# A change to a kernel

A Trainium2 kernel in Tile for eight cores. Each change is traced through the code before it is run; then its result is given, and at the end why.

## The inputs

From the reference program:

~~~python
D_MODEL = 2048
BATCH = 1
SEQ = 128
DEPTH = 2
DEC_BATCH = 1
DEC_SEQ = 128
PAST_LEN = 128
GRID_W = 64
A_WIDTH = 1024
A_HEADS = 8
A_DK = A_WIDTH // A_HEADS
A_DV = A_WIDTH // A_HEADS
B_WIDTH = 1024
B_GROUPS = 4
B_CHUNK = 128
C_GROUPS = 4
SCAN_CHUNK = 64
D_FF = 5632
CONV_W = 3
N_HGRN_LAYERS = (DEPTH + 1) // 2
IN_WIDTH_0 = 5 * A_WIDTH + 2 * B_WIDTH
IN_SPLITS = (A_WIDTH, 2 * A_WIDTH, 3 * A_WIDTH, 4 * A_WIDTH, 5 * A_WIDTH, 5 * A_WIDTH + B_WIDTH)
EPS = 1e-6
kernel_name = 'hybrid_hgrn2_gmlp_fnet_convffn_diffusion_step'
_first_inputs = setup_float32
_narrow_inputs = setup_float32
~~~

The reference program's inputs, by name, type and shape, before any split over the cores:

~~~text
x_prompt: bfloat16 [1, 128, 2048]
x_sample: bfloat16 [1, 128, 2048]
state_l0_hgrn: bfloat16 [1, 2, 8, 128, 128]
c: bfloat16 [1, 2048]
c_ctx: bfloat16 [2048]
mod_w_0: bfloat16 [2048, 12288]
mod_b_0: bfloat16 [12288]
norm1_0: bfloat16 [2048]
w_in_0: bfloat16 [2048, 7168]
hgrn_lb: bfloat16 [2, 2, 1024]
hgrn_gnorm_0: bfloat16 [128]
gmlp_vnorm_0: bfloat16 [1024]
gmlp_ws_0: bfloat16 [4, 128, 128]
gmlp_bs_0: bfloat16 [4, 128]
w_out_0: bfloat16 [2048, 2048]
norm2_0: bfloat16 [2048]
ffn_up_0: bfloat16 [2048, 11264]
ffn_conv_w_0: bfloat16 [3, 11264]
ffn_conv_b_0: bfloat16 [11264]
ffn_down_0: bfloat16 [5632, 2048]
mod_w_1: bfloat16 [2048, 12288]
mod_b_1: bfloat16 [12288]
norm1_1: bfloat16 [2048]
w_out_1: bfloat16 [2048, 2048]
norm2_1: bfloat16 [2048]
ffn_up_1: bfloat16 [2048, 11264]
ffn_conv_w_1: bfloat16 [3, 11264]
ffn_conv_b_1: bfloat16 [11264]
ffn_down_1: bfloat16 [5632, 2048]
final_norm: bfloat16 [2048]
~~~

## The kernel

This version passes the check below.

~~~python
import numpy as np
import ml_dtypes
from concourse import mybir
import concourse.bass as bass
BF = mybir.dt.bfloat16
F = mybir.dt.float32
U16 = mybir.dt.uint16
AF = mybir.ActivationFunctionType
ALU = mybir.AluOpType
EPS = 1e-6
GROUPS = [list(range(8))]
def input_shard_spec():
    return {}
def _tables():
    f = np.arange(512, dtype=np.float64)
    ang = 2 * np.pi * np.outer(f, f) / 512.0
    cc, ss = np.cos(ang) / 16.0, np.sin(ang) / 16.0
    dd = np.stack([np.concatenate([cc[:, h * 256:(h + 1) * 256], ss[:, h * 256:(h + 1) * 256]], axis=1) for h in range(2)])
    n = np.arange(128, dtype=np.float64)
    an = 2 * np.pi * np.outer(n, n) / 128.0
    sq = np.concatenate([np.cos(an) / 16.0, -np.sin(an) / 16.0], axis=1)
    j = np.arange(128)[:, None] % 64
    i = np.arange(64)[None, :]
    mf = (j <= i).astype(np.float32)
    mb = (j >= i).astype(np.float32)
    pm = np.zeros((8, 8), np.float32)
    for r in range(8):
        pm[r, (r // 2) * 2:(r // 2) * 2 + 2] = 1.0
    b = ml_dtypes.bfloat16
    return dd.astype(b), np.concatenate([sq, np.eye(128), mf, mb], axis=1).astype(b), pm
def kernel(tc, ins, outs):
    nc = tc.nc
    v, s, g, pe, sp = nc.vector, nc.scalar, nc.gpsimd, nc.tensor, nc.sync
    dft_np, const_np, pm_np = _tables()
    dft_d = nc.inline_tensor(dft_np, "dft_tab")
    const_d = nc.inline_tensor(const_np, "const_tab")
    pm_d = nc.inline_tensor(pm_np, "pair_tab")
    W2 = 4
    pid = sp.partition_id()
    vpid = v.partition_id()
    spid = s.partition_id()
    NG = 4
    from contextlib import ExitStack
    with ExitStack() as st:
        cp = st.enter_context(tc.sbuf_pool(name="cp", bufs=1))
        wp = st.enter_context(tc.sbuf_pool(name="wp", bufs=10))
        k1 = st.enter_context(tc.sbuf_pool(name="k1", bufs=1))
        kr = st.enter_context(tc.sbuf_pool(name="kr", bufs=2))
        pa = st.enter_context(tc.psum_pool(name="pa", bufs=4))
        pb = st.enter_context(tc.psum_pool(name="pb", bufs=4))
        sa = st.enter_context(ExitStack())
        ka = sa.enter_context(tc.sbuf_pool(name="ka", bufs=1))
        kp = sa.enter_context(tc.sbuf_pool(name="kpa", bufs=2))
        hist, wp2 = [], []
        def throttle(ins, n):
            hist.append((ins, n))
            room, j = 1200000, len(hist) - 1
            while j >= 0 and room >= hist[j][1]:
                room -= hist[j][1]
                j -= 1
            if j >= 0:
                tc.add_manual_dep(ins.ins, hist[j][0].ins.name, mybir.DependencyInfo(mybir.DependencyClass.Sync, mybir.DependencyReason.DATA), reason="dma depth")
        def wtile(side=False):
            if side:
                return wp2[0].tile([128, 4096], BF, name="v", tag="v")
            return wp.tile([128, 4096], BF, name="w", tag="w")
        def psA():
            return pa.tile([128, 512], F, name="acc", tag="acc")
        def psS():
            return pb.tile([128, 512], F, name="sm", tag="sm")
        def psT():
            return pb.tile([128, 1024], BF, name="smt", tag="sm")
        def bc_mid(ap, n):
            return ap.unsqueeze(1).to_broadcast([ap.shape[0], n, ap.shape[1]])
        ones = cp.tile([128, 1], BF, name="ones")
        v.memset(ones[:], 1.0)
        onesb = cp.tile([128, 128], BF, name="onesb")
        v.memset(onesb[:], 1.0)
        onesf = cp.tile([128, 128], F, name="onesf")
        v.memset(onesf[:], 1.0)
        mhalf = cp.tile([128, 1], F, name="mhalf")
        v.memset(mhalf[:], -0.5)
        identf = cp.tile([128, 128], F, name="identf")
        rst = cp.tile([128, 4, 33], F, name="rst")
        v.memset(rst[:], 0.0)
        v.memset(rst[:, :, 0:1], 1.0)
        fx = [ka.tile([128, 2, 4, 33], F, name=f"fx{t}") for t in range(2)]
        for t in range(2):
            v.memset(fx[t][:, 0, :, 32:33], 0.0)
            v.memset(fx[t][:, 1, :, 0:1], 0.0)
        rowsE = cp.tile([128, 128], BF, name="rowsE")
        rowsA = cp.tile([128, 128], BF, name="rowsA")
        rowsB = cp.tile([128, 128], BF, name="rowsB")
        g.memset(rowsE[:], 0.0)
        g.memset(rowsA[:], 0.0)
        g.memset(rowsB[:], 0.0)
        sct = [cp.tile([128, 2, 64], BF, name=f"sct{t}") for t in range(2)]
        vz = [cp.tile([128, 2, 128], BF, name=f"vz{t}") for t in range(2)]
        msg = [ka.tile([128, 8, 128], BF, name=f"msg{t}") for t in range(2)]
        for t in range(2):
            g.memset(msg[t][:], 0.0)
            g.memset(sct[t][:], 0.0)
            g.memset(vz[t][:], 0.0)
        wd5 = cp.tile([128, 2048], BF, name="wd5")
        g.memset(wd5[64:128, :], 0.0)
        act_ = [cp.tile([128, 6, 128], BF, name=f"act{t}") for t in range(2)]
        for t in range(2):
            g.memset(act_[t][64:128, 5, :], 0.0)
        small = []
        def load(out, in_):
            throttle(sp.dma_start(out=out, in_=in_), 2 * int(np.prod(out.shape)))
            if small:
                o, i = small.pop(0)
                sp.dma_start(out=o, in_=i)
        craw = cp.tile([128, 2, 16], BF, name="craw")
        sp.dma_start(out=craw[:, 0, :], in_=ins["c_ctx"][:].rearrange("(p k) -> p k", k=16))
        sp.dma_start(out=craw[:, 1, :], in_=ins["c"][0, :].rearrange("(p k) -> p k", k=16))
        xin = [ins["x_prompt"][0], ins["x_sample"][0]]
        xo = [cp.tile([128, 256], BF, name=f"xo{t}") for t in range(2)]
        for t in range(2):
            sp.dma_start(out=xo[t][:], in_=xin[t][:, bass.ds(pid * 256, 256)])
        consts = cp.tile([128, 512], BF, name="consts")
        sp.dma_start(out=consts[:], in_=const_d[:, :])
        v.tensor_copy(identf[:], consts[:, 256:384])
        seqC, seqS = consts[:, 0:128], consts[:, 128:256]
        ident = consts[:, 256:384]
        modw = [ins["mod_w_0"], ins["mod_w_1"]]
        def load_mod(l, j, side=False):
            w = wtile(side)
            wv = w[:].rearrange("p (k c) -> p k c", c=256)
            src = modw[l][:, bass.ds(pid * 256 + j * 2048, 256)].rearrange("(p k) c -> p k c", k=16)
            for h in range(NG):
                n = 16 // NG
                load(wv[:, n * h:n * h + n, :], src[:, n * h:n * h + n, :])
            return wv
        wm_sc = load_mod(0, 1)
        sp.dma_start(out=rowsE[0:12, :], in_=ins["mod_b_0"][:].rearrange("(j c) -> j c", j=6)[:, bass.ds(pid * 256, 256)].rearrange("j (a c) -> j a c", a=2))
        sp.dma_start(out=rowsE[12:14, :], in_=ins["norm1_0"][bass.ds(pid * 256, 256)].rearrange("(a c) -> a c", a=2))
        wm_sh = load_mod(0, 0)
        def row(tile, r0, src, n):
            small.append((tile[r0:r0 + n, :], src))
        row(rowsA, 34, ins["hgrn_lb"][:, :, bass.ds(pid * 128, 128)], 4)
        row(rowsA, 38, ins["hgrn_gnorm_0"][:].unsqueeze(0), 1)
        row(rowsA, 39, ins["gmlp_vnorm_0"][bass.ds(pid * 128, 128)].unsqueeze(0), 1)
        wsr = cp.tile([128, 128], BF, name="wsr")
        small.append((wsr[:], ins["gmlp_ws_0"][bass.ds(pid // 2, 1), :, :].rearrange("a p q -> (a p) q")))
        bsB = cp.tile([128, 128], BF, name="bsB")
        small.append((bsB[:], ins["gmlp_bs_0"][bass.ds(pid // 2, 1), :].to_broadcast([128, 128])))
        pm = cp.tile([128, 8], F, name="pm")
        small.append((pm[:], pm_d[bass.ds(pid, 1), :].to_broadcast([128, 8])))
        st0 = cp.tile([128, 2, 128], BF, name="st0")
        small.append((st0[:], ins["state_l0_hgrn"][0, :, bass.ds(pid, 1), :, :].rearrange("d a k v -> k (d a) v")))
        for i, nm in enumerate(["norm2_0", "norm1_1", "norm2_1", "final_norm"]):
            row(rowsA, 26 + 2 * i, ins[nm][bass.ds(pid * 256, 256)].rearrange("(a c) -> a c", a=2), 2)
        row(rowsA, 12, ins["mod_b_1"][:].rearrange("(j c) -> j c", j=6)[:, bass.ds(pid * 256, 256)].rearrange("j (a c) -> j a c", a=2), 12)
        for l in range(2):
            cw, cb = ins[f"ffn_conv_w_{l}"], ins[f"ffn_conv_b_{l}"]
            b0 = 44 * l
            for h in range(2):
                o = 5632 * h
                row(rowsB, b0 + 15 * h, cw[:, bass.ds(pid * 704 + o, 640)].rearrange("t (i c) -> t i c", c=128), 15)
                row(rowsB, b0 + 33 + 5 * h, cb[bass.ds(pid * 704 + o, 640)].rearrange("(i c) -> i c", c=128), 5)
                small.append((rowsB[b0 + 30:b0 + 33, 64 * h:64 * h + 64], cw[:, bass.ds(pid * 704 + o + 640, 64)]))
                small.append((rowsB[b0 + 43:b0 + 44, 64 * h:64 * h + 64], cb[bass.ds(pid * 704 + o + 640, 64)].unsqueeze(0)))
        vdst = [k1.tile([128, 8, 1], F, name=f"vdst{t}") for t in range(2)]
        adst = [[k1.tile([128, 2080], BF, name=f"adst{t}{i}") for i in range(3)] for t in range(2)]
        stdst = k1.tile([128, 8, 256], BF, name="stdst")
        allo = [stdst[:]] + [x[:] for x in vdst + adst[0] + adst[1]]
        cc = st.enter_context(tc.collective(replica_groups=GROUPS, shared_outs=allo, sems=29))
        semi = [0]
        def slots(tile, n):
            return tile[:, 0:8 * n].rearrange("p (r f) -> p r f", f=n)
        def bcast(dst, src, repeat=None, rearrange=None):
            sem = cc.sems[semi[0]]
            semi[0] += 1
            inc = cc.remote_dma_broadcast_einops(dst, src, remote_sem=sem, repeat=repeat, rearrange=rearrange)
            cc.wait_inc(sem, inc, acquire=[dst])
        def rsqrt(out, in_, scale):
            v.tensor_scalar(out, in_, scale, EPS, op0=ALU.mult, op1=ALU.add)
            g.tensor_tensor(out, out, mhalf[:], op=ALU.pow)
        sc = cp.tile([128, 2, 16], BF, name="sc")
        s.activation(sc[:], craw[:], AF.Silu)
        def columns(rt, nm):
            p = psT()
            pe.transpose(p[:, 0:128], rt[:], ident)
            c = cp.tile([128, 128], F, name=nm)
            v.tensor_copy(c[:], p[:, 0:128])
            return c
        colE = columns(rowsE, "colE")
        modv = [cp.tile([128, 12, 2], F, name=f"modv{l}") for l in range(2)]
        svec = [[cp.tile([128, 2, 2], F, name=f"svec{l}{i}") for i in range(2)] for l in range(2)]
        pay = [[[cp.tile([128, 260], BF, name=f"pay{t}{l}{i}") for i in range(2)] for l in range(2)] for t in range(2)]
        def mod_mm(l, j, wv):
            p = psS()
            for ct in range(2):
                for k in range(16):
                    pe.matmul(p[:, 2 * ct:2 * ct + 2], wv[:, k, ct * 128:(ct + 1) * 128], sc[:, :, k], start=k == 0, stop=k == 15)
            mb = colE[:, 2 * j:2 * j + 2] if l == 0 else colA[:, 12 + 2 * j:14 + 2 * j]
            mv = modv[l][:, 2 * j:2 * j + 2, :]
            v.tensor_tensor(mv, p[:, 0:4].rearrange("p (a b) -> p a b", b=2), mb.unsqueeze(2).to_broadcast([128, 2, 2]), op=ALU.add)
            if j in (1, 4):
                i = j // 4
                nw = colE[:, 12:14] if l + i == 0 else colA[:, 24 + 4 * l + 2 * i:26 + 4 * l + 2 * i]
                v.scalar_tensor_tensor(svec[l][i][:], mv, 1.0, nw.unsqueeze(2).to_broadcast([128, 2, 2]), op0=ALU.add, op1=ALU.mult)
            if j in (0, 3):
                for t in range(2):
                    v.tensor_copy(pay[t][l][j // 3][:, 0:258].rearrange("p (a b) -> p a b", b=129)[:, :, 128], mv[:, :, t])
        mod_mm(0, 1, wm_sc)
        mod_mm(0, 0, wm_sh)
        def residual(l, j, t, p, x, xn=None, cts=(0, 1)):
            if xn is None:
                xn = kr.tile([128, 2, 128], F, name="xr", tag=f"xr{t}", bufs=2)
            for ct in cts:
                v.scalar_tensor_tensor(xn[:, ct, :], p[:, ct * 128:(ct + 1) * 128], modv[l][:, 2 * j + ct, t:t + 1], x[:, ct, :], op0=ALU.mult, op1=ALU.add)
            return xn
        def squares(x, sqx=None, cts=(0, 1)):
            if sqx is None:
                sqx = kr.tile([128, 2, 128], BF, name="sqx", tag="sqx", bufs=3)
            s.activation(sqx[:, cts[0]:cts[-1] + 1, :], x[:, cts[0]:cts[-1] + 1, :], AF.Square)
            return sqx
        def send_ss(sqx, out):
            pss = psS()
            for ct in range(2):
                pe.matmul(pss[:, 0:1], sqx[:, ct, :], ones[:], start=ct == 0, stop=ct == 1)
            v.tensor_copy(out[:, 0:1], pss[:, 0:1])
            v.tensor_tensor(out[:, 1:2], pss[:, 0:1], out[:, 0:1], op=ALU.subtract)
        def payload(l, i, t, x, sqx=None, cts=(0, 1)):
            pl = pay[t][l][i]
            sqx = squares(x, sqx, cts)
            for ct in cts:
                v.tensor_scalar(pl[:, ct * 129:ct * 129 + 128], x[:, ct, :], svec[l][i][:, ct, t:t + 1], None, op0=ALU.mult)
            return sqx
        def send(l, i, t, sqx, dst):
            pl = pay[t][l][i]
            send_ss(sqx, pl[:, 258:260])
            bcast(slots(dst, 260), pl[:], repeat="R p f -> S p R f")
        def row_scale(dst, n):
            rq = kr.tile([128, 1], F, name="rq", tag="rq")
            v.reduce_sum(rq[:], slots(dst, n)[:, :, n - 2:n], axis=mybir.AxisListType.XY)
            rsqrt(rq[:], rq[:], 1.0 / 2048)
            return rq
        def hx_tile(dst, k, n=129):
            return slots(dst, 260)[:, k // 2, (k % 2) * 129:(k % 2) * 129 + n]
        def scales(dst):
            rq = row_scale(dst, 260)
            dg = kr.tile([128, 128], F, name="dg", tag="dg")
            v.tensor_scalar(dg[:], identf[:], rq[:], None, op0=ALU.mult)
            pr = psS()
            pe.matmul(pr[:, 0:128], onesf[:], dg[:], start=True, stop=True)
            rb = kr.tile([128, 128], F, name="rb", tag="rb")
            s.copy(rb[:], pr[:, 0:128])
            return rb
        x0T = []
        for t in range(2):
            p = psT()
            for k in range(2):
                pe.transpose(p[:, k * 128:(k + 1) * 128], xo[t][:, k * 128:(k + 1) * 128], ident)
            x0 = cp.tile([128, 2, 128], F, name=f"x0T{t}")
            v.tensor_copy(x0[:].rearrange("p a b -> p (a b)"), p[:, 0:256])
            x0T.append(x0)
        for t in range(2):
            send(0, 0, t, payload(0, 0, t, x0T[t]), adst[t][1])
        def load_wo(l):
            w = wtile(l == 1)
            wv = w[:].rearrange("p (k c) -> p k c", c=256)
            src = ins[f"w_out_{l}"][:, bass.ds(pid * 256, 256)].rearrange("(k p) c -> p k c", p=128)
            for h in range(NG):
                n = 16 // NG
                load(wv[:, n * h:n * h + n, :], src[:, n * h:n * h + n, :])
            return wv
        def load_up(l):
            up = ins[f"ffn_up_{l}"]
            wA = []
            for h in range(2):
                w = wtile()
                wv = w[:].rearrange("p (k c) -> p k c", c=256)
                src = up[:, bass.ds(pid * 704 + 5632 * h, 256)].rearrange("(k p) c -> p k c", p=128)
                for q_ in range(NG):
                    n = 16 // NG
                    load(wv[:, n * q_:n * q_ + n, :], src[:, n * q_:n * q_ + n, :])
                wA.append(wv)
            if l:
                m1[5] = load_mod(1, 5, True)
            wB = []
            for q_ in range(4):
                w = wtile()
                wv = w[:, 0:3584].rearrange("p (k h c) -> p k h c", h=2, c=448)
                for h in range(2):
                    src = up[:, bass.ds(pid * 704 + 5632 * h + 256, 448)].rearrange("(k p) c -> p k c", p=128)
                    for z in range(2):
                        load(wv[:, 2 * z:2 * z + 2, h, :], src[:, 4 * q_ + 2 * z:4 * q_ + 2 * z + 2, :])
                wB.append(wv)
            return wA, wB
        win = ins["w_in_0"]
        wblk = []
        for o, n in ((0, 2), (2, 2)):
            w = wtile()
            wv = w[:].rearrange("p (k c) -> p k c", c=256)
            src = win[:, bass.ds(pid * 896 + o * 128, 256)].rearrange("(k p) c -> p k c", p=128)
            for h in range(NG):
                m = 16 // NG
                load(wv[:, m * h:m * h + m, :], src[:, m * h:m * h + m, :])
            for i in range(2):
                wblk.append([wv[:, k, i * 128:(i + 1) * 128] for k in range(16)])
        wc = []
        src = win[:, bass.ds(pid * 896 + 512, 384)].rearrange("(k p) c -> p k c", p=128)
        for q_ in range(2):
            w = wtile()
            wv = w[:, 0:3072].rearrange("p (k c) -> p k c", c=384)
            for h in range(2):
                load(wv[:, 4 * h:4 * h + 4, :], src[:, 8 * q_ + 4 * h:8 * q_ + 4 * h + 4, :])
            wc.append(wv)
        for i in range(3):
            wblk.append([wc[k // 8][:, k % 8, i * 128:(i + 1) * 128] for k in range(16)])
        rcv = [slots(adst[t][2], 128) for t in range(2)]
        mixw = [load_mod(0, j) for j in (2, 4, 3)] + [load_wo(0)]
        wts0 = load_up(0)
        E_ = mybir.EngineType
        st.enter_context(tc.manual_schedule(engines={E_.PE, E_.DVE, E_.Activation, E_.Pool}))
        rbs = [None, None]
        def evac(t, grp, p):
            rb = rbs[t]
            n = len(grp)
            pv = p[:, 0:129 * n].rearrange("p (i c) -> p i c", c=129)
            wsh = kp.tile([128, 3], F, name="wsh", tag="wsh")
            v.tensor_copy(wsh[:, 0:n], pv[:, :, 128])
            pu = kp.tile([128, 3, 128], F, name="pu", tag="pu")
            v.tensor_tensor(pu[:, 0:n, :], pv[:, :, 0:128], bc_mid(rb[:], n), op=ALU.mult)
            for j, i in enumerate(grp):
                if j == 0 or (t == 0 and j == 1 and n == 3):
                    v.tensor_scalar(msg[t][:, bass.ds((vpid * 7 + i) % 8, 1), :], pu[:, j:j + 1, :], wsh[:, j:j + 1], None, op0=ALU.add)
                else:
                    s.activation(msg[t][:, bass.ds((spid * 7 + i) % 8, 1), :], pu[:, j:j + 1, :], AF.Identity, bias=wsh[:, j:j + 1])
        def small_vectors():
            colA = columns(rowsA, "colA")
            p = psT()
            pe.transpose(p[:, 0:128], wsr[:], ident)
            wsT = cp.tile([128, 128], BF, name="wsT")
            v.tensor_copy(wsT[:], p[:, 0:128])
            lb4 = colA[:, 34:38].rearrange("p (d l) -> p d l", l=2)
            lbd = cp.tile([128, 2], F, name="lbd")
            v.tensor_tensor(lbd[:].unsqueeze(2), lb4[:, :, 0:1], lb4[:, :, 1:2], op=ALU.subtract)
            s.activation(lbd[:], lbd[:], AF.Tanh, scale=0.5)
            lb = [cp.tile([128, 2], F, name=f"lb{i}") for i in range(3)]
            v.tensor_scalar(lb[0][:], lbd[:], -0.25, 0.25, op0=ALU.mult, op1=ALU.add)
            v.tensor_scalar(lb[1][:], lbd[:], 0.25, 0.75, op0=ALU.mult, op1=ALU.add)
            v.tensor_scalar(lb[2][:], lbd[:], 0.25, -0.25, op0=ALU.mult, op1=ALU.add)
            gn5 = cp.tile([128, 2], F, name="gn5")
            v.tensor_scalar(gn5[:, 0:1], colA[:, 38:39], float(128 ** -0.5), None, op0=ALU.mult)
            v.tensor_scalar(gn5[:, 1:2], colA[:, 39:40], 0.5, None, op0=ALU.mult)
            return colA, wsT, lb, gn5
        for gi, grp in enumerate(((0, 1), (2, 3), (4, 5, 6))):
            pt_ = [psA(), psA()]
            for ch in range(4):
                for t in range(2):
                    for j, i in enumerate(grp):
                        for k in range(4 * ch, 4 * ch + 4):
                            pe.matmul(pt_[t][:, j * 129:(j + 1) * 129], wblk[i][k], hx_tile(adst[t][1], k), start=k == 0 and j == 0, stop=k == 15 and j == len(grp) - 1)
                if gi == 0 and ch >= 2:
                    rbs[ch - 2] = scales(adst[ch - 2][1])
            if gi == 1:
                colA, wsT, (lbo, lbt, lbn), gn5 = small_vectors()
            for t in range(2):
                evac(t, grp, pt_[t])
                if gi == 2:
                    bcast(rcv[t], msg[t][:].rearrange("p s c -> p (s c)"), rearrange="R p (S c) -> S p R c")
        def typ(t, b, pr):
            return rcv[t][:, bass.ds((pr + (b + 1)) // 8 + b, 1), :]
        def sub(tile, off, dims):
            a = tile[:]
            return bass.AP(tensor=a.tensor, offset=a.offset + off, ap=[list(a.ap[0])] + dims)
        def cut_(tile, off, ds, cs):
            return sub(tile, off, [[ds, 2], [cs, 2], [1, 32]])
        first = (0, 1)
        abt, fsb_ = [None, None], [None]
        def gla(t):
            FX = fx[t]
            E = kp.tile([128, 2, 128], F, name="E", tag="E")
            for i, b in enumerate((1, 2)):
                s.activation(E[:, i:i + 1, :], typ(t, b, spid), AF.Tanh, scale=0.5)
            iv = kp.tile([128, 2, 128], BF, name="iv", tag="iv")
            for i, b in enumerate((3, 6)):
                v.tensor_copy(iv[:, i:i + 1, :], typ(t, b, vpid))
            psc = psA()
            v.memset(psc[:, 0:128], 0.0)
            pv = psT()
            for i in range(2):
                pe.transpose(pv[:, i * 128:(i + 1) * 128], iv[:, i, :], ident)
            KK = kp.tile([128, 2, 128], F, name="KK", tag="KK")
            for d in range(2):
                v.tensor_scalar(sub(FX, d * 66, [[33, 2], [133, 2], [1, 32]]), E[:, d, :].rearrange("p (c h t) -> p c h t", h=2, c=2), lbo[:, d:d + 1], lbt[:, d:d + 1], op0=ALU.mult, op1=ALU.add)
            xg = kp.tile([128, 2, 128], F, name="xg", tag="xg")
            s.copy(xg[:, 0, :], pv[:, 128:256])
            s.copy(xg[:, 1:2, :], typ(t, 5, spid))
            x2 = kp.tile([128, 2, 128], F, name="x2", tag="x2")
            s.activation(x2[:], xg[:], AF.Square)
            s.activation(x2[:], x2[:], AF.Identity, scale=0.044715, bias=onesf[:, 0:1])
            g.tensor_tensor(x2[:], x2[:], xg[:], op=ALU.mult)
            for d in range(2):
                s.activation(KK[:, d, :], E[:, d, :], AF.Identity, scale=lbn[:, d:d + 1], bias=lbo[:, d:d + 1])
            q = kp.tile([128, 128], F, name="q", tag="q")
            s.activation(q[:].unsqueeze(1), typ(t, 0, spid), AF.Silu)
            s.activation(x2[:], x2[:], AF.Tanh, scale=0.7978845608028654)
            yield
            H = kp.tile([128, 2, 4, 33], F, name="H", tag="H")
            rs_ = rst[:].rearrange("p a b -> p (a b)")
            v.tensor_tensor_scan(sub(H, 132, [[1, 132]]), sub(FX, 132, [[1, 132]]), rs_, 0.0, op0=ALU.mult, op1=ALU.add)
            v.tensor_tensor_scan(sub(H, 131, [[-1, 132]]), sub(FX, 131, [[-1, 132]]), rs_, 0.0, op0=ALU.mult, op1=ALU.add)
            R = kp.tile([128, 2, 4, 33], F, name="R", tag="R")
            v.tensor_scalar(R[:], H[:], 1e-37, None, op0=ALU.max)
            K = kp.tile([128, 2, 128], BF, name="K", tag="K")
            Q = kp.tile([128, 2, 128], BF, name="Q", tag="Q")
            yield
            v.reciprocal(cut_(R, 133, -67, 33), cut_(R, 133, -67, 33))
            v.tensor_tensor(cut_(K, 0, 160, 64), cut_(H, 1, 197, 33), cut_(KK, 0, 160, 64), op=ALU.mult)
            v.tensor_tensor(cut_(K, 32, 96, 64), cut_(R, 133, -67, 33), cut_(KK, 32, 96, 64), op=ALU.mult)
            pk = psT()
            for d in range(2):
                pe.transpose(pk[:, d * 128:(d + 1) * 128], K[:, d, :], ident)
            gl = kp.tile([128, 2, 128], F, name="gl", tag="gl")
            v.scalar_tensor_tensor(gl[:], x2[:], 1.0, xg[:], op0=ALU.add, op1=ALU.mult)
            V = vz[t]
            for c in range(2):
                s.copy(V[64 * c:64 * c + 64, c, :], pv[64 * c:64 * c + 64, 0:128])
            KT = kp.tile([128, 2, 128], BF, name="KT", tag="KT")
            s.copy(KT[:].rearrange("p a b -> p (a b)"), pk[:, 0:256])
            vss = kp.tile([128, 1], F, name="vss", tag="vss")
            vj = kp.tile([128, 128], F, name="vj", tag="vj")
            s.activation(vj[:], gl[:, 0, :], AF.Square, accum_out=vss[:])
            bcast(vdst[t][:], vss[:], repeat="R p f -> S p R f")
            yield
            v.tensor_tensor(cut_(Q, 32, 96, 64), cut_(H, 133, -67, 33), cut_(q, 32, -32, 64), op=ALU.mult)
            v.reciprocal(cut_(R, 1, 197, 33), cut_(R, 1, 197, 33))
            v.tensor_tensor(cut_(Q, 0, 160, 64), cut_(R, 1, 197, 33), cut_(q, 0, 32, 64), op=ALU.mult)
            SC1 = kp.tile([128, 2, 2], F, name="SC1", tag="SC1")
            v.tensor_tensor(SC1[:].rearrange("p a b -> p (a b)"), H[:, 0, :, 0], H[:, 1, :, 32], op=ALU.mult)
            b2 = kp.tile([128, 2, 2], F, name="b2", tag="b2")
            v.tensor_tensor(b2[:, 0, :], sub(H, 164, [[-65, 2]]), sub(H, 33, [[197, 2]]), op=ALU.mult)
            def dec(i, d, c):
                if i == 1:
                    return SC1[:, d, c:c + 1]
                return H[:, 0, 2 * d + c, 0:1] if (i == 0) == (d == 0) else H[:, 1, 2 * d + c, 32:33]
            sq1 = kp.tile([128, 2, 128], BF, name="sq1", tag="sq1")
            sq0 = kp.tile([128, 2, 128], BF, name="sq0", tag="sq0")
            sx = kp.tile([128, 2, 128], BF, name="sx", tag="sx")
            if t == 1:
                v.tensor_tensor(b2[:, 1, :], sub(SC1, 0, [[3, 2]]), sub(H, 33, [[197, 2]]), op=ALU.mult)
                for d in range(2):
                    v.tensor_scalar(sq0[:, d, :], st0[:, d, :], dec(0, d, first[d]), None, op0=ALU.mult)
                    v.tensor_scalar(sx[:, d, :], st0[:, d, :], b2[:, 1, d:d + 1], None, op0=ALU.mult)
            yield
            pkv = psA()
            kvr = pkv[:].rearrange("p (d c x) -> p d c x", d=2, c=2)
            for d in range(2):
                if t == 1:
                    pe.matmul(kvr[:, d, first[d], :], KT[:, d, :], V[:, first[d], :], start=True, stop=True)
                else:
                    pe.matmul(kvr[:, d, :, :], KT[:, d, :], V[:], start=True, stop=True)
            for d in range(2):
                for c in range(2):
                    for hf in range(2):
                        j0 = 64 * c + 32 * hf
                        full = hf == d
                        i0 = 0 if full else 32 * hf
                        n = 64 if full else 32
                        pe.matmul(psc[j0:j0 + 32, 64 * d + i0:64 * d + i0 + n], K[:, d, j0:j0 + 32], Q[:, d, 64 * c + i0:64 * c + i0 + n], start=True, stop=True, tile_position=(0, j0))
            for d in range(2):
                if t == 0:
                    v.tensor_scalar(sq1[:, d, :], kvr[:, d, first[d], :], b2[:, 0, d:d + 1], None, op0=ALU.mult)
                else:
                    v.scalar_tensor_tensor(sq1[:, d, :], kvr[:, d, first[d], :], b2[:, 0, d:d + 1], sx[:, d, :], op0=ALU.mult, op1=ALU.add)
            v.copy_predicated(sct[t][:].rearrange("p d i -> p (d i)"), consts[:, 384:512].bitcast(U16), psc[:, 0:128])
            sg = kp.tile([128, 128], F, name="sg", tag="sg")
            s.activation(sg[:].unsqueeze(1), typ(t, 4, spid), AF.Silu)
            yield
            po = psA()
            for c in range(2):
                r_ = slice(64 * c, 64 * c + 64)
                mm = [(V[:, c, :], sct[t][:, d, :]) for d in range(2)]
                for d in range(2):
                    if c != first[d]:
                        mm.append((sq1[:, d, :], Q[:, d, r_]))
                    elif t == 1:
                        mm.append((sq0[:, d, :], Q[:, d, r_]))
                for n_, (lw, rw) in enumerate(mm):
                    pe.matmul(po[:, r_], lw, rw, start=n_ == 0, stop=n_ == len(mm) - 1)
            sqo = kp.tile([128, 128], BF, name="sqo", tag="sqo")
            s.activation(sqo[:], po[:, 0:128], AF.Square)
            prs = psS()
            pe.matmul(prs[:, 0:1], sqo[:], ones[:], start=True, stop=True)
            to = kp.tile([128, 128], F, name="to", tag="to")
            v.scalar_tensor_tensor(to[:], po[:, 0:128], gn5[:, 0:1], sg[:], op0=ALU.mult, op1=ALU.mult)
            yield
            vs2 = kp.tile([128, 1], F, name="vs2", tag="vs2")
            v8 = kp.tile([128, 8], F, name="v8", tag="v8")
            v.scalar_tensor_tensor(v8[:], vdst[t][:].rearrange("p a b -> p (a b)"), 1.0, pm[:], op0=ALU.mult, op1=ALU.mult, accum_out=vs2[:])
            rsqrt(vs2[:], vs2[:], 1.0 / 1024)
            ro = kp.tile([128, 1], F, name="ro", tag="ro")
            v.tensor_scalar(ro[:], prs[:, 0:1], 1.0 / 128 / 128, EPS, op0=ALU.mult, op1=ALU.add)
            g.tensor_tensor(ro[:], ro[:], mhalf[:], op=ALU.pow)
            yield
            vn = kp.tile([128, 128], BF, name="vn", tag="vn")
            v.tensor_scalar(vn[:], gl[:, 0, :], vs2[:], None, op0=ALU.mult)
            pm_ = psS()
            pe.matmul(pm_[:, 0:128], vn[:], wsT[:], start=True, stop=True)
            do = kp.tile([128, 128], F, name="do", tag="do")
            v.tensor_scalar(do[:], identf[:], ro[:], None, op0=ALU.mult)
            rs = psS()
            pe.matmul(rs[:, 0:128], onesf[:], do[:], start=True, stop=True)
            yield
            ab = k1.tile([128, 2, 128], BF, name=f"ab{t}")
            mx = kp.tile([128, 128], F, name="mx", tag="mx")
            v.scalar_tensor_tensor(mx[:], pm_[:, 0:128], gn5[:, 1:2], bsB[:], op0=ALU.mult, op1=ALU.add)
            v.scalar_tensor_tensor(ab[:, 1, :], mx[:], 0.5, gl[:, 1, :], op0=ALU.mult, op1=ALU.mult)
            v.tensor_tensor(ab[:, 0, :], to[:], rs[:, 0:128], op=ALU.mult)
            bcast(slots(adst[t][0], 256), ab[:].rearrange("p a b -> p (a b)"), repeat="R p f -> S p R f")
            if t == 0:
                yield
                fs = kp.tile([128, 2, 128], F, name="fs", tag="fs", bufs=1)
                fsb = k1.tile([128, 2, 128], BF, name="fsb")
                sd = kp.tile([128, 2], F, name="sd", tag="sd")
                for d in range(2):
                    c0, c1 = first[d], 1 - first[d]
                    v.tensor_tensor(sd[:, d:d + 1], dec(2, d, c0), dec(1, d, c1), op=ALU.mult)
                    v.tensor_scalar(fs[:, d, :], kvr[:, d, c0, :], sd[:, d:d + 1], None, op0=ALU.mult)
                    v.scalar_tensor_tensor(fsb[:, d, :], kvr[:, d, c1, :], dec(2, d, c1), fs[:, d, :], op0=ALU.mult, op1=ALU.add)
                fsb_[0] = fsb
        def ag_tile(dst, k):
            return slots(dst, 256)[:, k // 2, (k % 2) * 128:(k % 2) * 128 + 128]
        def out_proj(l, t, wv, dst):
            p = psS()
            for ct in range(2):
                for k in range(16):
                    wk = (k % 2) * 8 + k // 2 if l == 0 else k
                    pe.matmul(p[:, ct * 128:(ct + 1) * 128], wv[:, wk, ct * 128:(ct + 1) * 128], ag_tile(dst, k), start=k == 0, stop=k == 15)
            return p
        def load_down(l):
            dn = ins[f"ffn_down_{l}"]
            wd = []
            for i in range(3):
                if i < 2:
                    w = wtile()
                    wv = w[:].rearrange("p (k c) -> p k c", c=2048)
                else:
                    w = wtile()
                    wv = w[:, 0:2048].unsqueeze(1)
                for k in range(2 if i < 2 else 1):
                    kk = 2 * i + k
                    load(wv[:, k, :], dn[bass.ds(pid * 704 + kk * 128, 128), :])
                    wd.append(wv[:, k, :])
            load(wd5[0:64, :], dn[bass.ds(pid * 704 + 640, 64), :])
            wd.append(wd5[:])
            return wd
        def up_steps(l, t, wts, dst):
            wA, wB = wts
            act = act_[t]
            base = 44 * l
            r = 1 if t == 0 else 2
            T = 128 // r
            ps_ = {}
            def lhs(half, tile, k):
                if tile < 2:
                    return wA[half][:, k, tile * 128:(tile + 1) * 128]
                return wB[k // 4][:, k % 4, half, (tile - 2) * 128:(tile - 1) * 128]
            def col(kind, half, tile):
                if tile == 5:
                    c = base + (30 + kind if kind < 3 else 43)
                else:
                    c = base + (15 * half + kind * 5 + tile if kind < 3 else 33 + 5 * half + tile)
                return colB[:, c:c + 1]
            def groups(gi):
                return [(0, gi), (1, gi)] + ([(2, 5)] if gi == 2 else [])
            def step(gi, sel=None):
                grp = groups(gi)
                if not sel:
                    ps_[gi] = psA()
                p = ps_[gi]
                for i, (half, tile) in enumerate(grp):
                    if sel is not None and i != sel:
                        continue
                    for k in range(16):
                        if half == 2:
                            for h in range(2):
                                pe.matmul(p[64 * h:64 * h + 64, i * 129:(i + 1) * 129], wB[k // 4][:, k % 4, h, 384:448], hx_tile(dst, k), start=k == 0, stop=k == 15)
                        else:
                            pe.matmul(p[:, i * 129:(i + 1) * 129], lhs(half, tile, k), hx_tile(dst, k), start=k == 0, stop=k == 15)
            def scale():
                ps_["rb"] = scales(dst)
            def evac(gi):
                grp = groups(gi)
                n = len(grp)
                p = ps_[gi]
                cv = kp.tile([128, 3, 128], F, name="cv", tag="cv", bufs=3)
                pv = p[:, 0:129 * n].rearrange("p (i c) -> p i c", c=129)
                wsh = kp.tile([128, 3], F, name="wsh", tag="wsh")
                pu = kp.tile([128, 3, 128], F, name="pu", tag="puF", bufs=3)
                for a, b in ((0, 1), (1, 2)) if gi == 4 else ((0, n),):
                    v.tensor_copy(wsh[:, a:b], pv[:, a:b, 128])
                    v.tensor_tensor(pu[:, a:b, :], pv[:, a:b, 0:128], bc_mid(ps_["rb"][:], b - a), op=ALU.mult)
                    for i in range(a, b):
                        s.activation(pu[:, i, :], pu[:, i, :], AF.Identity, bias=wsh[:, i:i + 1])
                        half, tile = grp[i]
                        s.activation(cv[:, i, :], pu[:, i, :], AF.Identity, scale=col(1, half, tile), bias=col(3, half, tile))
                ps_[gi] = (grp, pu, cv)
            def taps(gi):
                grp, pu, cv = ps_[gi]
                n = len(grp)
                for tap in (0, 2):
                    for i, (half, tile) in enumerate(grp):
                        ur = pu[:, i, :].rearrange("p (r t) -> p r t", r=r)
                        orr = cv[:, i, :].rearrange("p (r t) -> p r t", r=r)
                        if tap == 0:
                            v.scalar_tensor_tensor(orr[:, :, 1:T], ur[:, :, 0:T - 1], col(0, half, tile), orr[:, :, 1:T], op0=ALU.mult, op1=ALU.add)
                        else:
                            v.scalar_tensor_tensor(orr[:, :, 0:T - 1], ur[:, :, 1:T], col(2, half, tile), orr[:, :, 0:T - 1], op0=ALU.mult, op1=ALU.add)
                ps_[gi] = parts = [(128, cv[:, 0, :], cv[:, 1, :], act[:, gi, :])]
                if n == 3:
                    vm = kp.tile([64, 128], F, name="vm", tag="vm")
                    v.tensor_copy(vm[:], cv[64:128, 2, :])
                    parts.append((64, cv[0:64, 2, :], vm[:], act[0:64, 5, :]))
                for z, (np_, gt, vl, o) in enumerate(parts):
                    e = kp.tile([128, 128], F, name="e", tag="e", bufs=3)
                    s.activation(e[0:np_, :], gt, AF.Silu)
                    parts[z] = (np_, e, vl, o)
            def mults(gi):
                for np_, e, vl, o in ps_[gi]:
                    v.tensor_tensor(o, e[0:np_, :], vl, op=ALU.mult)
            def pipe(gi):
                if gi < 5:
                    evac(gi)
                if gi >= 2:
                    mults(gi - 2)
                if gi >= 1:
                    taps(gi - 1)
                if gi == 5:
                    mults(4)
            return act, [lambda sel=None, gi=gi: step(gi, sel) for gi in range(5)], [lambda gi=gi: pipe(gi) for gi in range(6)], scale
        def half(dst, h, n=128):
            return dst[:, 1024 * h:1024 * h + 8 * n].rearrange("p (r f) -> p r f", f=n)
        def down_steps(l, t, wd, act, dst):
            part = k1.tile([128, 2048], BF, name="part", tag=f"part{t}")
            ps_ = {}
            def step(i):
                if i == 0:
                    for b in range(4):
                        ps_[b] = psA()
                for b in range(4):
                    w = wd[i].rearrange("p (s h c) -> p h s c", h=2, c=128)[:, b // 2, 4 * (b % 2):4 * (b % 2) + 4, :]
                    pe.matmul(ps_[b][:], act[:, i, :], w, start=i == 0, stop=i == 4)
            def evac():
                for b in range(4):
                    if b % 2:
                        v.tensor_copy(part[:, 512 * b:512 * b + 512], ps_[b][:])
                        h = b // 2
                        bcast(half(dst, h), part[:, 1024 * h:1024 * h + 1024], rearrange="R p (S c) -> S p R c")
                    else:
                        s.copy(part[:, 512 * b:512 * b + 512], ps_[b][:])
            return [lambda i=i: step(i) for i in (0, 1, 2, 5, 3, 4)], evac
        def ffn_sum(l, t, dst, x, xn, h):
            p = psS()
            for R in range(8):
                pe.matmul(p[:, 128 * h:128 * h + 128], half(dst, h)[:, R, :], ident, start=R == 0, stop=R == 7)
            return residual(l, 5, t, p, x, xn, (h,))
        def fourier_a(t, src):
            hg = kp.tile([128, 2, 2, 129], BF, name="hg", tag="hg")
            v.tensor_copy(hg[:].rearrange("p a b c -> p a (b c)"), slots(src, 260)[:, bass.ds(vpid // 2 * 2, 2), 0:258])
            rq = row_scale(src, 260)
            py = psS()
            for k in range(4):
                pe.matmul(py[:], hg[:, k // 2, k % 2, 0:128], dft[:, k, :], start=k == 0, stop=k == 3)
            pz = psS()
            for ct in range(2):
                for k in range(4):
                    pe.matmul(pz[:, ct:ct + 1], dft[:, k, ct * 128:(ct + 1) * 128], hg[:, k // 2, k % 2, 128:129], start=k == 0, stop=k == 3)
            sz = kp.tile([128, 2], F, name="sz", tag="sz")
            v.tensor_scalar(sz[:], pz[:, 0:2], 8.0, None, op0=ALU.mult)
            y = kp.tile([128, 512], BF, name="y", tag="y")
            s.activation(y[:], py[:], AF.Identity, scale=rq[:])
            return y, sz
        def fourier_b(t, y, sz, dst):
            pf = psS()
            for ct in range(2):
                pe.matmul(pf[:, ct * 128:(ct + 1) * 128], y[:, ct * 128:(ct + 1) * 128], seqC, start=True, stop=False)
                pe.matmul(pf[:, ct * 128:(ct + 1) * 128], y[:, 256 + ct * 128:256 + (ct + 1) * 128], seqS, start=False, stop=True)
            ft = kp.tile([128, 2, 128], BF, name="ft", tag="ft")
            pfv = pf[:, 0:256].rearrange("p (a b) -> p a b", b=128)
            v.tensor_copy(ft[:], pfv)
            v.tensor_tensor(ft[:, :, 0], pfv[:, :, 0], sz[:], op=ALU.add)
            bcast(slots(dst, 256), ft[:].rearrange("p a b -> p (a b)"), repeat="R p f -> S p R f")
        def last(t):
            src, dst = adst[t][0], adst[t][1]
            xo_, sx_, xg, xf, pt = [None], [None], [], [], []
            def l1(h):
                xo_[0] = ffn_sum(1, t, src, x[t], xo_[0], h)
                sx_[0] = squares(xo_[0], sx_[0], (h,))
                xf.append(kp.tile([128, 128], BF, name="xf", tag=f"xf{t}"))
                v.tensor_scalar(xf[h][:], xo_[0][:, h, :], colA[:, 32 + h:33 + h], None, op0=ALU.mult)
            def l2(h):
                xg.append(kp.tile([128, 128 + 2 * h], BF, name="xgo", tag=f"xgo{h}"))
                pt = psT()
                pe.transpose(pt[:, 0:128], xf[h][:], ident)
                v.tensor_copy(xg[h][:, 0:128], pt[:, 0:128])
                if h:
                    send_ss(sx_[0], xg[1][:, 128:130])
                bcast(half(dst, h, 128 + 2 * h), xg[h][:], repeat="R p f -> S p R f")
            def l3():
                rq = kr.tile([128, 1], F, name="rq", tag="rq")
                v.reduce_sum(rq[:], half(dst, 1, 130)[:, :, 128:130], axis=mybir.AxisListType.XY)
                rsqrt(rq[:], rq[:], 1.0 / 2048)
                yo = k1.tile([128, 8, 2, 128], BF, name="yo", tag=f"part{t}")
                for q_ in range(2):
                    r4 = slice(4 * q_, 4 * q_ + 4)
                    for h in range(2):
                        v.tensor_scalar(yo[:, r4, h, :], half(dst, h, 128 + 2 * h)[:, r4, 0:128], rq[:], None, op0=ALU.mult)
                    sp.dma_start(out=outs[t][0, :, 1024 * q_:1024 * q_ + 1024], in_=yo[:, r4, :, :].rearrange("p a b c -> p (a b c)"))
            return lambda: l1(0), lambda: l1(1), lambda: l2(0), lambda: l2(1), l3
        x = [None, None]
        tmp = {}
        gs = [gla(0), gla(1)]
        def out1(t):
            tmp[t] = out_proj(0, t, mixw[3], adst[t][0])
        def out1b(t):
            x[t] = residual(0, 2, t, tmp[t], x0T[t])
            tmp[t] = payload(0, 1, t, x[t])
        def out2(t):
            send(0, 1, t, tmp[t], adst[t][1])
        def mixers(order):
            for a in order:
                if a in mixj:
                    mod_mm(0, a, mixj[a])
                else:
                    next(gs[a - 10], None)
        mixj = {2: mixw[0], 4: mixw[1], 3: mixw[2]}
        mixers((2, 4, 10, 3, 10, 10, 10, 11, 10, 11, 10, 10, 11, 10, 10, 11, 11, 11, 11))
        out1(0)
        mixers((11,))
        out1b(0)
        out2(0)
        mixers((11, 10))
        sa.close()
        k1 = st.enter_context(tc.sbuf_pool(name="kb", bufs=1, reuse_waits="tile"))
        kp = st.enter_context(tc.sbuf_pool(name="kpb", bufs=2, reuse_waits="tile"))
        wp2.append(st.enter_context(tc.sbuf_pool(name="wp2", bufs=W2, reuse_waits="tile")))
        while small:
            o, i = small.pop(0)
            sp.dma_start(out=o, in_=i)
        colB = columns(rowsB, "colB")
        def run(steps):
            for f_ in steps:
                f_()
        wd0 = load_down(0)
        w05 = load_mod(0, 5, True)
        m1 = {}
        m1[1] = load_mod(1, 1, True)
        m1[0] = load_mod(1, 0, True)
        dft = k1.tile([128, 4, 512], BF, name="dft")
        load(dft[:], dft_d[bass.ds(pid % 2, 1), :, :].rearrange("a (k p) f -> p (a k) f", p=128))
        m1[2] = load_mod(1, 2, True)
        wo1 = load_wo(1)
        m1[4] = load_mod(1, 4, True)
        m1[3] = load_mod(1, 3, True)
        def chain(t):
            a, b, c = adst[t][0], adst[t][1], adst[t][2]
            xn = [None]
            def c1(h):
                xn[0] = ffn_sum(0, t, c, x[t], xn[0], h)
                tmp[t] = payload(1, 0, t, xn[0], tmp[t] if h else None, (h,))
                if h:
                    x[t] = xn[0]
            def c2():
                send(1, 0, t, tmp[t], a)
            def c3():
                tmp[t] = fourier_a(t, a)
            def c4():
                fourier_b(t, *tmp[t], b)
            def c5():
                x[t] = residual(1, 2, t, out_proj(1, t, wo1, b), x[t])
                tmp[t] = payload(1, 1, t, x[t])
            def c6():
                send(1, 1, t, tmp[t], c)
            return lambda: c1(0), lambda: c1(1), c2, c3, c4, c5, c6
        def m(j):
            return lambda: mod_mm(1, j, m1[j])
        def states():
            bcast(stdst[:], fsb_[0][:].rearrange("p a b -> p (a b)"), repeat="R p f -> S p R f")
        def store_states():
            for d in range(2):
                sp.dma_start(out=outs[2][0, d].rearrange("r k v -> k r v"), in_=stdst[:].rearrange("p r (d v) -> p r d v", d=2)[:, :, d, :])
        ap, uP, eP, sP = up_steps(0, 0, wts0, adst[0][1])
        as_, uS, eS, sS = up_steps(0, 1, wts0, adst[1][1])
        dP, fP = down_steps(0, 0, wd0, ap, adst[0][2])
        dS, fS = down_steps(0, 1, wd0, as_, adst[1][2])
        c = chain(0)
        run([uP[0], sP, lambda: out1(1), lambda: out1b(1), eP[0], uP[1], lambda: out2(1), eP[1], uP[2], eP[2], uP[3], eP[3], uP[4], eP[4],
             dP[0], dP[1], dP[2], dP[3], eP[5], dP[4], dP[5], fP, lambda: mod_mm(0, 5, w05), m(1)])
        run([lambda: uS[0](0), c[0], c[1], m(0), c[2], lambda: uS[0](1), sS, c[3], eS[0], m(2), c[4], uS[1], eS[1], m(4), c[5], m(3), c[6],
             uS[2], eS[2], uS[3], eS[3], uS[4], eS[4], dS[0], dS[1], dS[2], dS[3], eS[5], dS[4], dS[5], fS])
        wts1 = load_up(1)
        wd1 = load_down(1)
        ap, uP, eP, sP = up_steps(1, 0, wts1, adst[0][2])
        as_, uS, eS, sS = up_steps(1, 1, wts1, adst[1][2])
        dP, fP = down_steps(1, 0, wd1, ap, adst[0][0])
        dS, fS = down_steps(1, 1, wd1, as_, adst[1][0])
        c = chain(1)
        f0, f1 = last(0), last(1)
        run([uP[0], sP, lambda: uP[1](0), c[0], c[1], eP[0], lambda: uP[1](1), c[2], eP[1], uP[2], c[3], eP[2], lambda: uP[3](0), c[4],
             lambda: uP[3](1), eP[3], uP[4], c[5], eP[4], states, dP[0], dP[1], c[6], dP[2], dP[3], eP[5], dP[4], dP[5], fP, m(5),
             uS[0], sS, f0[0], f0[1], eS[0], uS[1], f0[2], f0[3], eS[1], uS[2], eS[2], uS[3], eS[3], uS[4], eS[4],
             dS[0], dS[1], dS[2], dS[3], eS[5], dS[4], dS[5], fS, f0[4], f1[0], f1[1], f1[2], f1[3]])
        store_states()
        f1[4]()
~~~

## The check

Each version is built for the chip and then run in the instruction-level simulator with its race detector on. The run must end, and the outputs must be finite and agree with the reference within bounds. A version can fail by a data race, a semaphore race, a deadlock, NaN or inf, wrong values, a read of memory that it has not written, or a refusal by the build. The simulator fills memory that was never written with NaN and refuses most reads of bytes that still belong to an earlier tile. Tile gives a tile its slot at its first write; tiles of one tag take their slots in the order in which the code first writes them, while other ready work may be reordered; a deadlock over slots is found when the kernel is built.

## Change 1, to the kernel above

~~~diff
--- before.py
+++ after.py
@@ -46,8 +46,8 @@
         wp = st.enter_context(tc.sbuf_pool(name="wp", bufs=10))
         k1 = st.enter_context(tc.sbuf_pool(name="k1", bufs=1))
         kr = st.enter_context(tc.sbuf_pool(name="kr", bufs=2))
-        pa = st.enter_context(tc.psum_pool(name="pa", bufs=4))
-        pb = st.enter_context(tc.psum_pool(name="pb", bufs=4))
+        pa = st.enter_context(tc.psum_pool(name="pa", bufs=5))
+        pb = st.enter_context(tc.psum_pool(name="pb", bufs=3))
         sa = st.enter_context(ExitStack())
         ka = sa.enter_context(tc.sbuf_pool(name="ka", bufs=1))
         kp = sa.enter_context(tc.sbuf_pool(name="kpa", bufs=2))
@@ -626,10 +626,10 @@
                 for np_, e, vl, o in ps_[gi]:
                     v.tensor_tensor(o, e[0:np_, :], vl, op=ALU.mult)
             def pipe(gi):
+                if gi >= 2:
+                    mults(gi - 2)
                 if gi < 5:
                     evac(gi)
-                if gi >= 2:
-                    mults(gi - 2)
                 if gi >= 1:
                     taps(gi - 1)
                 if gi == 5:
@@ -791,10 +791,12 @@
         dP, fP = down_steps(0, 0, wd0, ap, adst[0][2])
         dS, fS = down_steps(0, 1, wd0, as_, adst[1][2])
         c = chain(0)
+        def part_(f_, n):
+            return lambda: f_(n)
         run([uP[0], sP, lambda: out1(1), lambda: out1b(1), eP[0], uP[1], lambda: out2(1), eP[1], uP[2], eP[2], uP[3], eP[3], uP[4], eP[4],
-             dP[0], dP[1], dP[2], dP[3], eP[5], dP[4], dP[5], fP, lambda: mod_mm(0, 5, w05), m(1)])
-        run([lambda: uS[0](0), c[0], c[1], m(0), c[2], lambda: uS[0](1), sS, c[3], eS[0], m(2), c[4], uS[1], eS[1], m(4), c[5], m(3), c[6],
-             uS[2], eS[2], uS[3], eS[3], uS[4], eS[4], dS[0], dS[1], dS[2], dS[3], eS[5], dS[4], dS[5], fS])
+             dP[0], dP[1], part_(uS[0], 0), dP[2], dP[3], eP[5], dP[4], dP[5], fP, lambda: mod_mm(0, 5, w05), m(1), part_(uS[0], 1), sS])
+        run([c[0], c[1], m(0), eS[0], c[2], uS[1], eS[1], m(2), c[3], part_(uS[2], 0), c[4], part_(uS[2], 1), part_(uS[2], 2), m(4), c[5], m(3), eS[2], c[6],
+             uS[3], eS[3], uS[4], eS[4], dS[0], dS[1], dS[2], dS[3], eS[5], dS[4], dS[5], fS])
         wts1 = load_up(1)
         wd1 = load_down(1)
         ap, uP, eP, sP = up_steps(1, 0, wts1, adst[0][2])
@@ -803,8 +805,8 @@
         dS, fS = down_steps(1, 1, wd1, as_, adst[1][0])
         c = chain(1)
         f0, f1 = last(0), last(1)
-        run([uP[0], sP, lambda: uP[1](0), c[0], c[1], eP[0], lambda: uP[1](1), c[2], eP[1], uP[2], c[3], eP[2], lambda: uP[3](0), c[4],
-             lambda: uP[3](1), eP[3], uP[4], c[5], eP[4], states, dP[0], dP[1], c[6], dP[2], dP[3], eP[5], dP[4], dP[5], fP, m(5),
+        run([uP[0], sP, part_(uP[1], 0), c[0], c[1], eP[0], part_(uP[1], 1), c[2], eP[1], uP[2], c[3], eP[2], part_(uP[3], 0), c[4],
+             part_(uP[3], 1), eP[3], uP[4], eP[4], states, dP[0], dP[1], eP[5], c[5], dP[2], dP[3], c[6], dP[4], dP[5], fP, m(5),
              uS[0], sS, f0[0], f0[1], eS[0], uS[1], f0[2], f0[3], eS[1], uS[2], eS[2], uS[3], eS[3], uS[4], eS[4],
              dS[0], dS[1], dS[2], dS[3], eS[5], dS[4], dS[5], fS, f0[4], f1[0], f1[1], f1[2], f1[3]])
         store_states()
~~~

### Trace

1. Hunks in order.
 - Pools: `pa` (tag "acc") goes from 4 to 5 buffers, `pb` (tag "sm", shared by `psS` and `psT`) from 4 to 3.
 - `pipe(gi)`: `mults(gi - 2)` now precedes `evac(gi)`. Tags cv, puF, wsh, e, vm and the tiles `act_`.
 - Layer 0 runs: new helper `part_`. `uS[0]` part 0 moves between `dP[1]` and `dP[2]`; part 1 and `sS` go to the end of the first run. The second run reorders `eS[0]`, `c[..]`, `m(..)` and splits `uS[2]` three ways.
 - Layer 1 run: two lambdas become `part_`; `c[5]` and `c[6]` move into the `dP` steps, and `eP[5]` moves up.

2. PSUM space. Each tile is [128,512] fp32 or [128,1024] bf16, 2048 bytes, one bank. 5 + 3 = 8 banks, and the Trainium skill's PSUM page gives 8 per partition. It fits exactly.

3. Do 3 "sm" buffers suffice in the mixers? The four compute engines are under `manual_schedule`, so take code order. In `gla` the "sm" tiles are: `pv` (segment 1, last read by the V copies in 3), `pk` (3 to 3), `prs` (6 to 7), `pm_` and `rs` (8 to 9). The order list, by "sm" allocation:
 - `10` seg 1: pv0. `3`: a mod tile, read at once. Seg 3: pk0, then pv0 and pk0 are free.
 - `11` seg 1: pv1. `10` seg 6: prs0, freed in seg 7. `11` seg 3: pk1, then pv1 and pk1 are free.
 - `10` seg 8: pm_0, rs0, freed in seg 9. `11` seg 6: prs1, freed in seg 7.
 - `out1(0)`: p, held for `out1b`. `11` seg 8: pm_1, rs1. Now three are live.
 - `out1b(0)` reads p in `residual`; then `out2(0)` needs pss: pm_1, rs1 and pss, three again.
 - `mixers((11, 10))` frees pm_1 and rs1.
 
 The peak is 3.

4. Under strict rotation, must a tile wait for one released later? Number pv0=0, mod=1, pk0=2, pv1=3, prs0=4, pk1=5, pm_0=6, rs0=7, prs1=8, p=9, pm_1=10, rs1=11, pss=12. Tile n needs n-3 released first: 3 after pv0 (done in seg 3), 6 after pv1 (done in `11` seg 3), 7 after prs0, 8 after pk1, 9 after pm_0, 10 after rs0, 11 after prs1 (seg 7 precedes seg 8), 12 after p, which is released by `out1b(0)` just before `out2(0)`. No wait points forward.

5. The other "sm" users. `scales`, `mod_mm`, `send_ss`, `columns`, `small_vectors`, `ffn_sum`, `fourier_b`, `l2` in `last` and the x0 transposes each read their tile inside the same call. `fourier_a` holds py and pz, both read before it returns. `out_proj` in `out1(1)` is read by the next list entry, `out1b(1)`; in `c5` at once. At most two are live. The shrink closes.

6. "acc" in the mixers: psc0, psc1, pkv0, po0, pkv1, po1. pkv0 lives until t=0's last segment (`kvr` in fs/fsb). With 5, po1 is the sixth and takes psc0's slot, released by `copy_predicated` in seg 5. Then `uP[0]` and `uP[1]` take slots already released; pkv0's is released by the final `10`. Closed.

7. "acc" in run 1. `uP[0..4]` are each read by their `evac`, before the next allocation. `dP[0]` takes four (`for b in range(4)`). `part_(uS[0], 0)` then runs `if not sel: ps_[gi] = psA()` with sel 0: a fifth, all five live, limit met exactly. Would 4 buffers have hung? Yes, but 5 exist. `fP` reads the four; `eS[0]` reads the fifth. In run 2, `uS[1]` follows `fP` and so finds a slot. `dS[0]` wants four after `eS[4]`, and all uS tiles are released. Layer 1 has `uS[0]` after `fP`. Closed.

8. Split groups. `part_(uS[2], 0)` allocates; sel 1 and 2 do not, since both are truthy. `groups(2)` has three entries, so parts 0, 1, 2 cover it. Could part 1's `start=k == 0` damage part 0? The skill's PSUM page says the flag clears written bits over the bank, not data; part 0 has reached k=15, and nothing accumulates on it again. The open `dP` accumulations sit in four other banks, so uS[0]'s start does not clear them. `part_` binds its function as an argument, so the later rebinding of `uS` is harmless.

9. Sources of the early uS[0]. It reads `hx_tile(adst[1][1], k)`, filled by `out2(1)`, which stands before `uP[2]` in the same list. `sS` makes `ps_["rb"]` from the same buffer and precedes `eS[0]`. Tag "rb" has 2 buffers: rbs[0], rbs[1], sP, sS in turn; sP's tile is last read in `eP[4]`, and sS does not need its slot. sS's slot belonged to rbs[1], finished in the gate groups.

10. `pipe`. `mults(gi - 2)` reads the e tiles left by `taps(gi - 2)` in pipe(gi-1): for gi=2, taps(0) ran in pipe(1); for gi=4, taps(2) in pipe(3), including vm; for gi=5, taps(3) in pipe(4), then taps(4) and mults(4) last. `ps_[gi-2]` already holds parts. cv is now released before `evac(gi)` takes a new one, so its live count falls. Order of mults before taps is unchanged, so e's three slots rotate as before. P and S pipes do not interleave: `eS[0]` follows `eP[5]`.

11. Down steps order is 0,1,2,5,3,4. act 0, 1 and 2 (with act 5) come from mults(0), (1), (2), in pipes 2, 3, 4; act 3 and 4 in pipe 5. `dP[4]` and `dP[5]` follow `eP[5]` in both runs; the layer 1 list has `eP[5]` earlier still. Closed.

12. Modulation order. `c[0]` needs `mod_mm(0, 5)` and `m(1)` (svec[1][0]): both in run 1. `c[2]` needs m(0)'s columns in `pay`: m(0) precedes it. `c[5]` needs m(2) and m(4): both precede. `c[6]` needs m(3): precedes. `tmp[0]` passes c1→c2, c3→c4, c5→c6 with nothing else writing it.

13. Weight slots. Side tiles load as w05, m1[1], m1[0], m1[2], wo1, m1[4], m1[3], then m1[5], with 4 slots. wo1 waits for `mod_mm(0, 5)`, m1[4] for m(1), m1[3] for m(0), m1[5] for m(2); each precedes the use of the waiting tile. For "w", load_up(1) and load_down(1) wait on layer 0 uses, all before layer 1. No cycle.

14. Could a peer's broadcast overwrite a buffer still being read on another core? adst[0][1] is next written by `c[4]`; its sender has received every core's `c[2]` payload, which follows that core's fP and so all its uP reads. adst[0][2] by `c[6]`: its sender has received all `c[4]`, later than each core's ffn_sum reads. adst[1][1], now read earlier by uS[0] and sS, is rewritten by chain(1)'s `c[4]`, behind fS. adst[1][2] by chain(1)'s `c[6]`: its sender holds all `c[4]` data. The layer 1 fP into adst[0][0] follows uP on chain(0)'s `c[6]` data, past fourier_a. All are ordered by data.

15. Semaphores: broadcasts number 2+2+2+2+2+4+6+1+4+4 = 29, equal to `sems=29`. Every core takes them in the same code order, each used once.

16. Weighing: the riskiest new access is uS[0]'s fifth accumulator during the open dP group; it closes on `bufs=5` with each uP tile read by its evac. Next is pss at `out2(0)`, closed by `out1b(0)` releasing p. No fault found; a pass is forecast.

Verdict before the run: it passes the check (chance of passing: 93 in 100).

### Result

The version passed the check.

## Why change 1 passed

A near version deadlocked:

~~~text
concourse.bass_interp.DeadlockException: Deadlock detected!
Tile v_1173 (needed by I-1174, InstDMACopy from kernel.py::111) is waiting for a slot of tag 'v' (without tag= or offset=, a tile's tag is its name) of pool 'wp2' (bufs=4); all of that tag's slots are held by v_1151, v_1156, v_1161, v_1168.
Tile acc_1539 (needed by I-1540, InstMatmult from kernel.py::586) is waiting for a slot of tag 'acc' (without tag= or offset=, a tile's tag is its name) of pool 'pa' (bufs=4); all of that tag's slots are held by acc_1527, acc_1528, acc_1529, acc_1530.
If the tiles on a line above must be live at the same time, raise bufs= for their tag or give some of them another tag.
[cut]
~~~

From that version to this one:

~~~diff
--- before.py
+++ after.py
@@ -47,6 +47,6 @@
         k1 = st.enter_context(tc.sbuf_pool(name="k1", bufs=1))
         kr = st.enter_context(tc.sbuf_pool(name="kr", bufs=2))
-        pa = st.enter_context(tc.psum_pool(name="pa", bufs=4))
-        pb = st.enter_context(tc.psum_pool(name="pb", bufs=4))
+        pa = st.enter_context(tc.psum_pool(name="pa", bufs=5))
+        pb = st.enter_context(tc.psum_pool(name="pb", bufs=3))
         sa = st.enter_context(ExitStack())
         ka = sa.enter_context(tc.sbuf_pool(name="ka", bufs=1))
~~~

The easiest place to break is `part_(uS[0], 0)`, placed between `dP[1]` and `dP[2]`. `dP[0]` has run `for b in range(4): ps_[b] = psA()`, and those four "acc" tiles stay held until `fP`, which comes later in the same list. `uS[0]` with sel 0 then runs `if not sel: ps_[gi] = psA()` and needs a fifth slot. PE runs in code order under `manual_schedule`, so the matmuls of `dP[2]` that would lead to `fP` stand behind the waiting one.

The near version has `bufs=4` there, and its message shows this: `acc_1539` waits while `acc_1527` to `acc_1530`, four consecutive tiles, hold every slot. They are the `dP` tiles: the eight numbers 1531 to 1538 between them and `acc_1539` fit the four matmuls each of `dP[0]` and `dP[1]`, and the next tile in code order is that of `uS[0]`. The stuck `v_1173` is likely a consequence: a side tile waits for a slot of `wp2` whose reader is a `mod_mm` behind the stuck matmul.

`pa` with `bufs=5` gives that fifth bank, and `pb` drops to 3 so that 5 + 3 fills the 8 banks a partition has, by the Trainium skill's PSUM page. Three "sm" buffers suffice because the code never holds more than three, the tightest point being `pss` in `out2(0)` after `out1b(0)` has read `p`.

The rule, from the code and the message: a tag's live tiles may not exceed its `bufs`.

The trace in hindsight. The forecast was right. Step 7 decided it: five live "acc" tiles, and its question whether 4 would hang is answered yes by the near version's message. Step 14 stands for adst[0][2]: `c[0]` and `c[1]`, which hold the ffn_sum reads, precede `c[4]` on each core. Step 1 misreads the layer 1 hunk: four lambdas become `part_`, not two (`uP[1]` and `uP[3]`, parts 0 and 1), and `c[6]` already stood among the `dP` steps, so only `c[5]` moves in. Neither slip bears on the result. Step 15's 29 broadcasts recount correctly: 2 sends, 2 messages, 2 `vdst`, 2 `ab`, 2 second sends, 4 from layer 0 down, 6 from the two chains, 1 state, 4 from layer 1 down, 4 last. The pass settles the slot counts of steps 3 to 7 and 13 for the build, and the ordering of step 14 for the simulator; a chip run is not run.

To carry over. When a step that takes a PSUM tile is moved inside another step's open accumulation under a manual schedule, count the tag's live tiles at that point against `bufs`, and recount the tag whose pool gave up the bank.
